# A change to a kernel

A Trainium2 kernel in raw Bass. Each change is traced through the code before it is run; then its result is given, and at the end why.

## The inputs

From the reference program:

~~~python
D_MODEL = 1024
BATCH = 1
SEQ = 512
DEPTH = 1
CHUNK = 64
EPS = 1e-6
A_HEADS = 8
A_KV_HEADS = 2
A_HEAD_DIM = 64
A_GROUP = A_HEADS // A_KV_HEADS
A_WINDOW = 128
A_WINDOW_CHUNKS = A_WINDOW // CHUNK
REL_BUCKETS = 32
REL_MAX_DIST = 128
B_HEADS = 4
B_KEY_DIM = 128
B_VAL_DIM = 128
B_CONV = 4
B_CONV_CH = 2 * B_HEADS * B_KEY_DIM + B_HEADS * B_VAL_DIM
MEM_LEN = 256
X_HEADS = 4
X_HEAD_DIM = 128
N_GROUPS = 4
EXPERTS_PER_GROUP = 8
N_EXPERTS = N_GROUPS * EXPERTS_PER_GROUP
TOP_K_IN_GROUP = 2
D_EXPERT = 256
IN_SIZES = (A_HEADS * A_HEAD_DIM, A_KV_HEADS * A_HEAD_DIM, A_KV_HEADS * A_HEAD_DIM,
            B_HEADS * B_KEY_DIM, B_HEADS * B_KEY_DIM, B_HEADS * B_VAL_DIM, B_HEADS * B_VAL_DIM,
            B_HEADS, B_HEADS, D_MODEL, D_MODEL)
IN_COLS = sum(IN_SIZES)
kernel_name = "hybrid_swa_gdn_hmoe_block"
~~~

The reference program's inputs, by name, type and shape:

~~~text
x: float32 [1, 512, 1024]
mem: float32 [1, 256, 1024]
rel_bias_table: float32 [32, 8]
norm_mix_g: float32 [1, 1024]
w_in: float32 [1, 1024, 4872]
a_sink: float32 [1, 8]
b_conv_w: float32 [1, 4, 1536]
b_A_log: float32 [1, 4]
b_dt_bias: float32 [1, 4]
b_norm_g: float32 [1, 128]
w_up_a: float32 [1, 512, 1024]
w_up_b: float32 [1, 512, 1024]
w_out: float32 [1, 1024, 1024]
norm_x_g: float32 [1, 1024]
norm_mem_g: float32 [1, 1024]
w_cq: float32 [1, 1024, 512]
w_ck: float32 [1, 1024, 512]
w_cv: float32 [1, 1024, 512]
w_co: float32 [1, 512, 1024]
norm_ffn_g: float32 [1, 1024]
w_group_router: float32 [1, 1024, 4]
b_group_router: float32 [1, 4]
w_expert_router: float32 [1, 1024, 32]
b_expert_router: float32 [1, 32]
w_exp_gate: float32 [1, 32, 1024, 256]
w_exp_up: float32 [1, 32, 1024, 256]
w_exp_down: float32 [1, 32, 256, 1024]
norm_final_g: float32 [1024]
~~~

## The kernel

This version passes the check below. Parts that the changes do not touch are left out, as marked.

~~~python
import itertools
from contextlib import ExitStack
import numpy as np
import concourse.bass as bass
from concourse import mybir
F32 = mybir.dt.float32
F32R = mybir.dt.float32r
I32 = mybir.dt.int32
ALU = mybir.AluOpType
ACT = mybir.ActivationFunctionType
AX = mybir.AxisListType.X
P = 128
# ... lines 13 to 20 left out
B_HEADS = 4
# ... lines 22 to 90 left out
def pieces_after(job):
    k = job[0]
    if k in ("kk", "tv") and job[1] % 2:
# ... lines 94 to 97 left out
def job_order():
# ... lines 99 to 109 left out
    jobs += [("ak",), ("av",)] + [("aq", j) for j in range(4)]
    def chunk_pair(a, b):
        out = []
        for kind in ("G", "kk", "tA", "qk", "tk", "tAT", "tv"):
# ... lines 114 to 119 left out
        for c in (a, b):
            out += [("u", c)] + [("o1", c)] * (c > 0) + [("S", c)] * (c < NT - 1) + [("o2", c)]
        return out
    delta = chunk_pair(0, 1) + chunk_pair(2, 3)
    pieces = [("gp", f, kk) if kk < KD - 1 else ("ga", f) for f in range(8) for kk in range(KD)]
    for job in delta:
# ... lines 126 to 131 left out
    pt = [[("pt", t, g) for g in range(4 if t else 2)] for t in range(NT)]
    jobs += sc[0] + [("gb", 0)] + sc[1] + [("gb", 1), ("gb", 2)] + pt[0] + sc[2] + [("gb", 3), ("pv", 0)]
    jobs += pt[1] + sc[3] + [("gb", 4)] + [("ty", c) for c in range(NT)] + [("pv", 1)] + pt[2] + [("gb", 5), ("pv", 2), ("gb", 6), ("gb", 7)]
    jobs += pt[3] + [("hT", "mem", t, q) for t in range(NM) for q in range(2)] + [("pv", 3)]
# ... lines 136 to 142 left out
    jobs += [("ck", 0, 0), turn[1][3], ("ck", 0, 1), ("ck", 1, 0), ("cq", 0), ("cq", 1), ("ck", 1, 1)] + [("xs", t, 0) for t in range(NT)]
    jobs += [("cq", 2), ("xp", 0, 0), ("xp", 1, 0), ("cq", 3), ("xw", 0), ("xw", 1)]
    jobs += [("xs", 0, 1), ("xs", 1, 1), ("xp", 2, 0), ("xp", 3, 0), ("xs", 2, 1), ("xw", 2), ("xw", 3), ("xp", 0, 1), ("xp", 1, 1), ("xv", 0)]
    jobs += [("xs", 3, 1), ("xp", 2, 1), ("xv", 1), ("co", 0, 0), ("xv", 2), ("co", 1, 0), ("xp", 3, 1), ("co", 0, 1), ("xv", 3)]
    turn = [[("hT", "ffn", t, q) for q in range(2)] for t in range(NT)]
    jobs += [turn[0][0], ("co", 1, 1), turn[0][1], turn[1][0], ("co", 2, 0), turn[1][1], ("rt", 0), ("co", 2, 1), ("rt", 1), ("pos", 0)]
    jobs += turn[2] + [("co", 3, 0), ("pos", 1), ("rt", 2), ("hT", "ffn", 3, 0), ("co", 3, 1), ("ra", 3), ("kr", 0), ("hT", "ffn", 3, 1), ("pos", 2), ("kr", 1), ("rt", 3)]
    jobs += [("g0", 0), ("g0", 1), ("pos", 3), ("g0", 2), ("g0", 3), ("ls",), ("gt",), ("most",)]
    return jobs
PARTIAL = ("gp", "wp", "g0", "ra", "xw")
# ... lines 153 to 159 stand in the diff
def split(job):
    return job[0] in ("conv", "z", "ak", "aq", "gp", "ga", "gb", "ua", "ub", "wp", "wo", "cq", "co")
def low_in_place(c):
    return c[0] in ("ua", "ub") or c == ("wo", 0) or (c[0] == "w_in" and (c[1] < C_BQ or c[1] >= C_GA))
def emptied_by(job):
    if job == ("g0", NT - 1):
        return "act"
    if job[0] in PARTIAL or job[0] == "kr":
        return None
    if job in COPIED_BY_DVE:
        return "dve"
    return "act" if job[0] in ON_ACT or job[:2] == ("hT", "ffn") else "dve"
def chunks_of(job):
# ... lines 173 to 177 left out
    if k == "aq":
        return [("w_in", C_AQ + 128 * (job[1] // 2))]
    if k in ("ak", "av"):
        return [("w_in", C_AK)]
    if k in ("gp", "ga"):
        return [("w_in", C_GA + 256 * (job[1] // 2))]
    if k == "gb":
# ... lines 185 to 193 left out
    if k == "cq":
        return [("cq", 256 * (job[1] // 2))]
# ... lines 196 to 198 left out
def program(nc, x, mem, rel_bias_table, norm_mix_g, w_in, a_sink, b_conv_w, b_A_log, b_dt_bias, b_norm_g,
# ... lines 200 to 206 left out
        for n, job in enumerate(j for j in jobs if emptied_by(j) == who):
            nth[job] = n + 1
    xmax_count, xsum_count, count = {}, {}, 0
    sums_after = {("xs", t, 0): [("xs", t - 1, 0)] * (t > 0) + [("xs", t, 0)] * (t == NT - 1) for t in range(NT)}
    sums_after |= {("xp", 2, 0): [("xs", 0, 1)], ("xs", 2, 1): [("xs", 1, 1), ("xs", 2, 1)], ("xs", 3, 1): [("xs", 3, 1)]}
    for job in jobs:
        if job[0] == "xs":
# ... lines 214 to 217 left out
    for job in jobs:
# ... lines 219 to 224 left out
    for job in jobs:
# ... lines 226 to 230 left out
    said = {("w_in", C_GB + 256): ("o2", NT - 1), ("ub", 0): ("cv", 0), ("cq", 0): ("wo", 1, 3), ("co", 512): ("xs", 3, 1)}
    for n in range(2, 7):
        said["w_in", C_BQ + 256 * n if n < 6 else C_BZ + 256] = ("conv", 2 * n - 3)
    for n, job in enumerate((("kk", 0), ("PX", 0, 1), ("kk", 2), ("PX", 2, 1))):
# ... lines 235 to 238 left out
    low_at = {("gb", 3) if job == ("gb", 2) else job: m for job, m in split_at.items()}
# ... lines 240 to 242 left out
    for n, job in enumerate(jobs):
        gates, routes = at["G", 0] <= n <= at["ga", 7], n >= at["ra", LAST_TILE]
        if job[0] in ("gp", "ga"):
# ... lines 246 to 252 left out
        elif job[0] in LATE_BANKS:
# ... lines 254 to 257 left out
        if job[0] in ("wp", "xw", "ra"):
            unfinished.add(bank_index[job])
        elif job[0] in ("wo", "xv") or job == ("rt", LAST_TILE):
# ... lines 261 to 267 left out
    with ExitStack() as ctx:
        def sb(name, shape, dt=F32):
            return ctx.enter_context(nc.sbuf_tensor(name, shape, dt))
        def sem(name):
            return ctx.enter_context(nc.semaphore(name))
        bank = ctx.enter_context(nc.psum_tensor("bank", [P, BANKS, 512], F32))
        xres = sb("xres", [P, NT, D])
# ... lines 275 to 306 left out
        zs = cut(NT * T, "p (i h d) -> p i h d", i=NT, h=B_HEADS)
# ... lines 308 to 311 left out
        av = cut(NT * P, "p (i t) -> p i t", i=NT)
        bias = rows[:, :, :].rearrange("p t d -> p (t d)")[:, 0:A_HEADS * A_KEYS].rearrange("p (h k) -> p h k", h=A_HEADS)
        o_flat = cut(2 * T)
        o_sb = [o_flat[:, T * c:T * c + T].rearrange("p (h l) -> p h l", h=B_HEADS) for c in range(2)]
# ... lines 316 to 318 left out
        work = {}
        work["a"] = work["w"] = cut(2 * T, "p (b h l) -> p b h l", b=2, h=B_HEADS)
        u_sb = cut(T, "p (h l) -> p h l", h=B_HEADS)
        state = cut(T, "p (h l) -> p h l", h=B_HEADS)
        xres_flat = xres[:, :, :].rearrange("p t d -> p (t d)")
        mem_rows = hT[:, 0:4, :].rearrange("p (m k) t -> p m (k t)", m=NM)
        for home, names in ((xres_flat, ("x", "at", "e", "bgk")),
                            (hT[:, :, :].rearrange("p k t -> p (k t)"), ("xt", "bv", "kd", "aqk"))):
            cut = cutter(home, KD * T)
            for name in names:
                work[name] = cut(2 * T, "p (b h l) -> p b h l", b=2, h=B_HEADS)
        work["p"] = work["e"]
        cut = cutter(rows[:, :, :].rearrange("p t d -> p (t d)"), 2 * D, A_HEADS * A_KEYS)
        diagonal, inverse, solved = cut(2 * TURN * B_HEADS), cut(P), cut(P, "p (k u r) -> p k u r", k=4, u=2)
        product = inverse.rearrange("p (k u r) -> p k u r", k=4, u=2)
        turned_rows = hT[:, :, :].rearrange("p k t -> p (k t)")[:, 0:2 * (32 * BLOCK + BLOCK)]
        o_sb += [work["bgk"][:, b] for b in range(2)]
# ... lines 336 to 339 left out
        ss_rows = [akT, av[:, :, :].rearrange("p i t -> p (i t)")]
# ... lines 341 to 368 left out
        a_log, dt_b = cut(B_HEADS), cut(B_HEADS)
# ... lines 370 to 376 left out
        rk16, neg_a, o_scale, one, neg_half = cut(16), cut(B_HEADS), cut(16), cut(1), cut(1)
# ... lines 378 to 390 left out
        before = cut(160, "p (t e) -> p t e", t=NT + 1)
# ... lines 392 to 414 left out
        def over_heads(m):
            return m.rearrange("p (o l) -> p o l", o=1).to_broadcast([P, B_HEADS, P])
        def per_head(s, c, n=P):
            return s[:, 4 * c:4 * c + 4].rearrange("p (h o) -> p h o", o=1).to_broadcast([P, B_HEADS, n])
# ... lines 419 to 429 left out
        done = sem("done")
# ... lines 431 to 442 left out
        silu_ready, sq_ready = sem("silu_ready"), sem("sq_ready")
        zth_ready, z_ready, zs_ready = sem("zth_ready"), sem("z_ready"), sem("zs_ready")
        ab_ready, ab_exp = sem("ab_ready"), sem("ab_exp")
        g_ready = sem("g_ready")
        cum_ready, cum_exp = sem("cum_ready"), sem("cum_exp")
        coef_ready = sem("coef_ready")
        diff_ready, dec_exp, dec_ready = sem("diff_ready"), sem("dec_exp"), sem("dec_ready")
# ... lines 450 to 456 stand in the diff
        merged_ready = sem("merged_ready")
        res_ready = sem("res_ready")
        grp_ready, grp_exp = sem("grp_ready"), sem("grp_exp")
        before_ready = sem("before_ready")
        oh_ready, slots_ready = sem("oh_ready"), sem("slots_ready")
        listed, list_ready, idx_ready = sem("listed"), sem("list_ready"), sem("idx_ready")
        w_rt_ready, ffn_rstd, dest_ready = sem("w_rt_ready"), sem("ffn_rstd"), sem("dest_ready")
# ... lines 464 to 480 left out
        step = {k: sem("step_" + k) for k in ("act", "dve", "pool")}
        def steps(eng, own):
# ... lines 483 to 486 left out
            def mark(ins, s=own):
                ins.then_inc(s, 1)
                count(s)
            def after(ins, s=own):
                ins.then_inc(s, 1)
                eng.wait_ge(s, count(s))
            def tell(s):
                eng.sem_inc(s, 1)
                count(s)
            return after, mark, tell, counted
        def job_done(eng, job):
            eng.wait_ge(done, at[job] + 1)
# ... lines 499 to 502 left out
        def chunk_free(eng, c):
            if c in part_of and not low_in_place(c):
                eng.wait_ge(w_lo, part_of[c] + 1)
            else:
                job_done(eng, last_use[c])
        def parts_free(eng, m):
            if before_part(m):
                job_done(eng, last_use[before_part(m)])
# ... lines 511 to 528 left out
        def half_bank(o, n):
            return o[:, 0:B_HEADS * P // 2].rearrange("p (h m b) -> p h m b", h=B_HEADS, b=LEVELS[n])
# ... lines 531 to 540 left out
        HALF = P // 2
# ... lines 542 to 551 left out
        small = [
            (cst[:, P:K_SLOT], consts[:, P:K_SLOT]), (rt[:, RT_SLOT:RT_SLOT + CAP + 2 * NT + 1], consts[:, K_SLOT:K_ALL]), (table[0:BUCKETS, :], rel_bias_table),
            (sink, everywhere(a_sink, A_HEADS)), (a_log, everywhere(b_A_log, B_HEADS)),
            (dt_b, everywhere(b_dt_bias, B_HEADS)), (gain_b, everywhere(b_norm_g, P)),
# ... lines 556 to 583 left out
        def chunk_source(c, lo):
# ... lines 585 to 590 left out
            w, width = {"w_in": (w_in, 256), "ub": (w_up_b, 512), "ck": (w_ck, 256),
                        "cv": (w_cv, 256), "cq": (w_cq, 256), "co": (w_co, 512)}[kind]
# ... lines 593 to 604 left out
        def _(sp):
# ... lines 606 to 612 left out
            for n, c in enumerate(chunks):
# ... lines 614 to 618 left out
                for v, j in itertools.product(range(2), range(2)) if interleaved(c) else []:
                    dst = chunk(c).rearrange("p (k j v c) -> p k j v c", j=2, v=2, c=HALF)[:, :, j, v, :]
                    src = w_in[0, :, c[1] + 256 * v + HALF * j:c[1] + 256 * v + HALF * j + HALF].rearrange("(k p) c -> p k c", p=P)
                    sp.dma_start(dst, src).then_inc(chunk_in[n % RING], 16)
                for lo in (0, HALF) if not interleaved(c) else []:
                    dst, src = chunk(c)[lo:lo + HALF, :].rearrange("p (k c) -> p k c", k=4 if c[0] in ("ua", "ub", "wo", "co") else 8), chunk_source(c, lo)
                    if n == 0:
                        dst, src = dst[:, 4:KD], src[:, 4:KD]
                    sp.dma_start(dst, src).then_inc(chunk_in[n % RING], 16)
                if n == RING - 1:
                    for dst, src in small:
                        sp.dma_start(dst, src).then_inc(small_in, 16)
                if n == RING + 1:
                    for dst, src in late:
                        sp.dma_start(dst, src).then_inc(late_in, 16)
                if n == place[("w_in", C_GB + 768)]:
                    job_done(sp, ("o2", NT - 1))
                    sp.dma_start(mem_rows, mem[0].rearrange("(t p) d -> p t d", p=P)).then_inc(mem_in, 16)
                if n == place[("ub", 512)]:
                    job_done(sp, ("pt", NT - 1, 3))
                    for t in range(NT):
                        sp.dma_start(xres[:, t, :], x[0, t * P:(t + 1) * P, :]).then_inc(x_in[t], 16)
                if n == place[("cq", 0)]:
# ... lines 642 to 644 left out
                if n == place[("co", 0)]:
                    job_done(sp, ("ck", 1, 1))
                    for i in range(3):
                        load_part(1, i)
            job_done(sp, ("cq", X_HEADS - 1))
# ... lines 650 to 654 left out
            job_done(sp, ("xs", NT - 1, 1))
            load_part(2, 0)
            job_done(sp, ("xv", NT - 1))
            load_part(2, 1)
            job_done(sp, ("co", NT - 1, 1))
# ... lines 660 to 701 left out
        def _(pool):
            after, _, _, _ = steps(pool, step["pool"])
            after(pool.memset(w_ab[:, :, 8:32], 0.0), cleared)
            after(pool.memset(neg_half, -0.5))
            def low_part(m):
# ... lines 707 to 711 left out
                for kk in range(0, KD, 2):
                    low, full, high = [by_row(tile)[:, kk:kk + 2, split_columns(c)] for tile in (low_of_chunk(c), chunk(c), high_of_chunk(c).bitcast(F32))]
                    after(pool.tensor_tensor(low, full, high, ALU.subtract), w_lo if kk == KD - 2 else step["pool"])
# ... lines 715 to 718 left out
            def totals(c):
                pool.wait_ge(oh_ready, 2 * c + 2)
                after(pool.tensor_tensor(before[:, c + 1, :], before[:, c, :], oh[2][:, c, :], ALU.add), before_ready)
                for j in range(2):
                    after(pool.tensor_scalar(dest_of[j][:, c, :], oh[j][:, c, :], dest_id[:, j * NT + c:j * NT + c + 1], None, ALU.mult), dest_ready if j else step["pool"])
            lead = chunk(split_chunks[0])
            pool.wait_ge(diag_ready, NT)
            for n in range(4):
                s = slice(n * CHUNK_W // 4, (n + 1) * CHUNK_W // 4)
                pool.wait_ge((lead_hi, w_hi)[n // 2], 1)
                after(pool.tensor_tensor(w_low[:, 0, s], lead[:, s], w_high[:, 0, s].bitcast(F32), ALU.subtract), w_lo if n == 3 else step["pool"])
            for t in range(NT):
                low_of_hT("mix", t)
            job_done(pool, ("hT", "mix", NT - 1, 1))
            for job in jobs:
# ... lines 734 to 749 left out
                for c in {("conv", 1): (0, 1), ("z", 1, 0): (0,), ("z", 1, 1): (1,)}.get(job, ()):
# ... lines 751 to 754 left out
                    for t in range(2):
                        after(pool.tensor_tensor(z[:, t], z[:, t], gains, ALU.mult), zs_ready if t else step["pool"])
                if job == ("aq", 0):
                    job_done(pool, ("ak",))
                    after(pool.memset(pt_prev[0:HALF, :, :], 0.0), cleared)
                if k == "G":
                    b = c % 2
                    pool.wait_ge(dec_exp, c + 1)
                    if c >= 2:
                        job_done(pool, ("tAT", c - 2))
# ... lines 765 to 770 stand in the diff
                    pr, over = prob[t][:, 2 * hp:2 * hp + 2], xstat[:, 16 * t + 12 + 2 * hp:16 * t + 14 + 2 * hp]
                    after(pool.tensor_tensor(pr, pr, over.rearrange("p (h o) -> p h o", o=1).to_broadcast([P, 2, MEM]), ALU.mult), xprob_ready)
                if k == "co" and c == 1:
                    n = 10 + job[1]
                    v, y, y2 = var[:, n:n + 1], rstd[:, n:n + 1], newton[:, n:n + 1]
                    if job[1] == LAST_TILE:
                        pool.wait_ge(squared, n + 1)
# ... lines 778 to 801 left out
            job_done(pool, ("g0", NT - 2))
# ... lines 803 to 884 left out
        def _(pe):
# ... lines 886 to 907 left out
            def emit(job):
                k, o = job[0], bank_of(job)
                oh4 = o.rearrange("p (h l) -> p h l", h=4)
# ... lines 911 to 924 left out
                if k == "hT":
                    _, phase, t, q = job
                    if phase in ("ffn", "x"):
                        job_empty(pe, ("co", t, q) if phase == "ffn" else ("wo", q, t))
                        for j in range(4):
                            ins = pe.transpose(oh4[:, j], xres[:, t, (4 * q + j) * P:(4 * q + j + 1) * P], ident)
                        return ins
                    elif phase == "mix":
                        pe.wait_ge(diag_ready, t + 1)
                        for j in range(4):
                            ins = sums(oh4[:, j], [(xres[:, t, (4 * q + j) * P:(4 * q + j + 1) * P], diag[:, t])])
                        return ins
                    pe.wait_ge(rows_ready, t + 1)
                    for j in range(4):
                        ins = pe.transpose(oh4[:, j], mem_rows[:, t, (4 * q + j) * P:(4 * q + j + 1) * P], ident)
# ... lines 940 to 1304 left out
        def _(act):
            after, _, tell, _ = steps(act, step["act"])
            def copy(o, i, s, scale=1.0):
                after(nc.scalar.activation(o, i, ACT.Copy, scale=scale), s)
            for dst, src in first:
                act.dma_start(dst, src).then_inc(first_in, 16)
            def high_part(m):
# ... lines 1312 to 1314 left out
                copy(*(by_row(tile)[:, :, split_columns(c)] for tile in (high_of_chunk(c), chunk(c))), w_hi)
            def high_of_hT(phase, t):
                if phase == "x":
                    job_done(act, ("wo", 1, t))
                for q in range(2):
                    job_empty(act, ("hT", phase, t, q))
                    copy(h_hi[:, 4 * q:4 * q + 4, t * P:(t + 1) * P], hT[:, 4 * q:4 * q + 4, t * P:(t + 1) * P], h_hi_ready[phase])
            def norm_rows(phase, tiles, source):
                base = NORM_TILES[phase]
                for t in range(tiles):
                    dst = rows[:, t % 2, :] if phase != "mem" else o_flat
                    if phase == "mix":
                        act.wait_ge(x_in[t], 16)
                    after(nc.scalar.activation(dst, source(t), ACT.Square, accum_out=squares[:, base + t:base + t + 1]), squared)
                if phase == "mix":
                    lead = chunk(split_chunks[0])
                    for half, (landed_on, n, ready) in enumerate(((lead_in, 16, lead_hi), (chunk_in[0], 32, w_hi))):
                        s = slice(half * CHUNK_W // 2, (half + 1) * CHUNK_W // 2)
                        act.wait_ge(landed_on, n)
                        copy(w_high[:, 0, s], lead[:, s], ready)
# ... lines 1335 to 1338 left out
                for t in range(tiles):
                    after(nc.scalar.activation(source(t), source(t), ACT.Copy, scale=rstd[:, base + t:base + t + 1]), rows_ready)
# ... lines 1341 to 1345 left out
            for n, job in enumerate(jobs):
                k, o = job[0], bank_of(job)
                oh4 = o.rearrange("p (h l) -> p h l", h=4)
# ... lines 1349 to 1352 left out
                if mine:
                    job_done(act, job)
                e = emptied["act"]
                if k == "o2":
                    act.wait_ge(o_raw, c + 1)
                    for h in range(B_HEADS):
                        n = 4 * c + h
                        after(nc.scalar.activation(oh4[:, h], o_sb[c][:, h], ACT.Square, accum_out=o_stat[:, n:n + 1]), e if h == 3 else step["act"])
# ... lines 1361 to 1374 left out
                if k == "conv":
# ... lines 1376 to 1378 left out
                    after(nc.scalar.activation(conv_th[:, c % 2, :], conv_y[:, c % 2, :], ACT.Tanh, scale=0.5), th_ready)
                    if 1 <= c <= 8:
                        i = c - 1
                        act.wait_ge(silu_ready, i + 1)
                        if i >= 6:
                            job_done(act, ("ss", 0))
                        after(nc.scalar.activation(conv_sq[i % 6], qkv[:, i, :], ACT.Square), sq_ready)
                if k == "ab":
# ... lines 1387 to 1391 left out
                    after(nc.scalar.activation(beta, beta, ACT.Tanh, scale=0.5), ab_exp)
                if k == "z":
                    job_done(act, job)
                    after(nc.scalar.activation(zs_of(job), o.rearrange("p (t c) -> p t c", t=2), ACT.Tanh, scale=0.5), zth_ready)
# ... lines 1396 to 1400 left out
                if k == "aq":
                    copy(aqT[:, c, :], o, e)
                if k == "ak":
                    copy(akT, o, e)
                if k == "av":
                    copy(av[:, :, :], oh4, e)
                if k in ("ga", "gb"):
                    if k == "ga" and c == 0:
                        act.wait_ge(silu_ready, 12)
                        job_done(act, ("ss", 1))
                    after(nc.scalar.activation((gate_a if k == "ga" else gate_b)[:, c, :], o, ACT.Tanh, scale=0.5), e)
# ... lines 1412 to 1419 left out
                if k == "pt":
                    g = c
                    if g < 2:
                        copy(pt_own[:, 4 * g:4 * g + 4, :], oh4, e)
                    else:
                        copy(pt_prev[HALF:P, 4 * (g - 2):4 * (g - 2) + 4, :], oh4[HALF:P], e)
                if k == "pv":
                    copy(yaT[:, :, c * P:(c + 1) * P], oh4, e)
                if k == "G":
                    act.wait_ge(diff_ready, c + 1)
                    after(nc.scalar.activation(work["e"][:, c % 2], work["e"][:, c % 2], ACT.Exp), dec_exp)
                if k == "tA":
                    act.wait_ge(a_ready, c + 1)
                    b = c % 2
                    by_column = diagonal.rearrange("p (m s) -> p s m", s=2 * B_HEADS)[:, B_HEADS * b:B_HEADS * b + B_HEADS]
# ... lines 1435 to 1440 stand in the diff
                    act.wait_ge(coef_ready, 1)
                    if c == 0:
                        act.wait_ge(zero_out, 16)
                    for name, s in (("bgk", s_bgk), ("kd", s_kd)):
                        for h in range(B_HEADS):
                            n = 4 * c + h
                            copy(work[name][:, c % 2, h], oh4[:, h], kside_ready if name == "kd" and h == 3 else step["act"], scale=s[:, n:n + 1])
                    tell(e)
                if k == "tv":
                    for h in range(B_HEADS):
                        n = 4 * c + h
                        copy(work["bv"][:, c % 2, h], oh4[:, h], v_ready if h == 3 else step["act"], scale=s_bv[:, n:n + 1])
                    tell(e)
                if k == "w":
                    copy(work["w"][:, c % 2], oh4, e, scale=-1.0)
                if k == "u":
                    copy(u_sb[:, :, :], oh4, e)
                if k == "ty":
                    copy(ybT[:, :, c * P:(c + 1) * P], oh4, e)
                if job in (("gb", 6), ("cv", 0)):
                    n, y, need = (0, yaT, ("pv", NT - 1)) if k == "cv" else (1, ybT, ("ty", NT - 1))
                    job_empty(act, need)
                    if n == 0:
                        job_done(act, ("hT", "mem", NM - 1, 1))
                    copy(y_hi[:, 4 * n:4 * n + 4, :], y, h_hi_ready["y"])
                if k == "ua":
                    act.wait_ge(merged_ready, c + 1)
                    copy(h_hi[:, c, :], gate_a[:, c, :], h_hi_ready["m"])
                if job == ("gb", 5):
# ... lines 1470 to 1478 left out
                if k == "cq":
                    copy(cqT[:, c, :], o, e, scale=float(P) ** -0.5)
                if k == "xs":
# ... lines 1482 to 1486 left out
                    for i in range(2):
                        h, so = 2 * hp + i, 16 * t
                        n = NORM_TILES["x"] + t
                        ins = nc.scalar.activation(prob[t][:, h, :], o[:, MEM * i:MEM * i + MEM], ACT.Exp, bias=xstat[:, so + 4 + h:so + 5 + h],
                                                   scale=rstd[:, n:n + 1], accum_out=xstat[:, so + 8 + h:so + 9 + h])
                        after(ins, e if i else step["act"])
                if k == "xp" and mine:
                    if job[1] >= 2:
                        job_done(act, ("xv", job[1] - 2))
                    copy(probT[job[1] % 2][:, 2 * c:2 * c + 2, :, :].rearrange("p h m t -> p (h m) t"), oh4, e)
                if k == "xv":
                    job_done(act, job)
                    copy(h_hi[:, 0:4, c * P:(c + 1) * P], oh4, h_hi_ready["ox"])
                if k == "co" and job[1] == LAST_TILE:
                    _, t, q = job
                    job_empty(act, job)
                    job_done(act, ("xv", t))
# ... lines 1504 to 1509 left out
                if job[:2] == ("hT", "ffn"):
                    _, _, t, q = job
                    copy(x_turned[t][:, 4 * q:4 * q + 4, :], oh4, e)
                    if (t, q) == (LAST_TILE, 1):
                        act.wait_ge(ffn_rstd, NT)
                        copy(normed_row[t], xres[:, t, :], hrow_ready, scale=rstd[:, 10 + t:11 + t])
                        act.dma_start(h_rows[t * P:(t + 1) * P, :], normed_row[t]).then_inc(last_hrow_out, 16)
                if k == "rt" and c < NT - 1:
                    act.wait_ge(ffn_rstd, c + 1)
                    job_done(act, job)
                    copy(x_row[c], xres[:, c, :], hrow_ready, scale=rstd[:, 10 + c:11 + c])
                if job == ("g0", NT - 1):
                    copy(first_rows, o, e)
# ... lines 1523 to 1528 left out
            def act_experts(i, count):
                for b in range(count):
                    e1, y = i * UNROLL + b + 1, b % DEEP
                    act.wait_ge(gu_done, e1)
                    nc.scalar.activation(gate_th, bank[:, 1, 0:P], ACT.Tanh, scale=0.5).then_inc(gth_ready, 1)
# ... lines 1534 to 1548 left out
            with act.If(most > CAP):
# ... lines 1550 to 1552 left out
                for r, e, n in rounds(act):
                    act.wait_ge(more_pe, n * 4 + 3)
                    nc.scalar.activation(gate_th, bank[:, 1, 0:P], ACT.Tanh, scale=0.5).then_inc(more_gth, 1)
# ... lines 1556 to 1565 left out
        def _(dve):
            after, mark, tell, counted = steps(dve, step["dve"])
            tt, ts, stt = nc.vector.tensor_tensor, nc.vector.tensor_scalar, nc.vector.scalar_tensor_tensor
            e = emptied["dve"]
            def rsqrt(o, v, n, s=None):
# ... lines 1571 to 1573 left out
                for i in range(3):
                    after(tt(tmp, o, o, ALU.mult))
                    after(stt(out=tmp, in0=tmp, scalar=-0.5, in1=v, op0=ALU.mult, op1=ALU.mult))
                    after(stt(out=o, in0=tmp, scalar=1.5, in1=o, op0=ALU.add, op1=ALU.mult), (s if i == 2 else None) or step["dve"])
# ... lines 1578 to 1595 left out
            def silu(i):
                dve.wait_ge(th_ready, i + 1)
                after(stt(out=qkv[:, i, :], in0=conv_th[:, i % 2, :], scalar=1.0, in1=conv_y[:, i % 2, :], op0=ALU.add, op1=ALU.mult), silu_ready)
# ... lines 1599 to 1606 left out
            def choose_experts(c):
# ... lines 1608 to 1612 left out
                after(stt(out=oh[2][:, c, :], in0=iota, scalar=sel_e[:, c, 1:2], in1=oh[0][:, c, :], op0=ALU.is_equal, op1=ALU.add), oh_ready)
                after(ts(oh[1][:, c, :], iota, sel_e[:, c, 1:2], None, ALU.is_equal), oh_ready)
            def invert_blocks(pair):
                after(nc.vector.tensor_copy(solved.rearrange("p k u r -> p (k u r)"), const(K_SEED)))
                dve.wait_ge(diagonal_ready, 2 * pair + 2)
                four_times = diagonal.rearrange("p (m o s) -> p m o s", o=1, s=2 * B_HEADS).to_broadcast([P, 2 * BLOCK, 4, 2 * B_HEADS])
                after(nc.vector.transpose(turned_rows[:, 0:4 * 256], four_times))
                own_block = turned_rows.rearrange("p (o u c) -> p o u c", o=1, u=2)
                for j in range(BLOCK - 1):
                    n = BLOCK - 1 - j
                    column = own_block[:, :, :, 33 * j + 1:33 * j + 1 + n].to_broadcast([P, 4, 2, n])
                    below, under = product[:, :, :, j + 1:BLOCK], solved[:, :, :, j + 1:BLOCK]
                    after(tt(below, column, solved[:, :, :, j:j + 1].to_broadcast([P, 4, 2, n]), ALU.mult))
                    after(tt(under, under, below, ALU.subtract))
                by_system = inverse.rearrange("p (s q k) -> p k q s", s=2 * B_HEADS, q=4)
                after(nc.vector.transpose(by_system, solved.rearrange("p k u r -> p (k u r)")))
                per_chunk = inverse.rearrange("p (b h o m) -> p b h o m", b=2, h=B_HEADS, o=1)
                own = cst[:, K_BLOCK:K_BLOCK + P // BLOCK].rearrange("p (o i n) -> p o i n", o=1, n=1).to_broadcast([P, B_HEADS, P // BLOCK, BLOCK])
                for b in range(2):
                    blocks = work["x"][:, b].rearrange("p h (i m) -> p h i m", m=BLOCK)
                    after(tt(blocks, per_chunk[:, b].to_broadcast([P, B_HEADS, P // BLOCK, BLOCK]), own, ALU.mult), x0_ready)
                for b in range(2):
                    after(nc.vector.transpose(work["xt"][:, b].rearrange("p h l -> p (h l)"), work["x"][:, b].rearrange("p h l -> p (h l)")))
            for job in jobs:
                k, o, c = job[0], bank_of(job), job[-1]
                oh4 = o.rearrange("p (h l) -> p h l", h=4)
# ... lines 1639 to 1644 left out
                if job == ("gb", 1):
                    job_empty(dve, ("o2", NT - 1))
# ... lines 1647 to 1652 left out
                if job in (("gb", 1), ("gb", 3)):
                    for ch, h in itertools.product((0, 1) if job[1] == 1 else (2, 3), range(B_HEADS)):
                        n = 4 * ch + h
                        ins = stt(out=zs[:, ch, h], in0=o_sb[ch][:, h], scalar=o_scale[:, n:n + 1], in1=zs[:, ch, h], op0=ALU.mult, op1=ALU.mult)
                        mark(ins) if h < 3 else after(ins, y_ready)
                if mine and k != "rt":
                    job_done(dve, job)
# ... lines 1660 to 1662 left out
                if k == "bias":
                    after(nc.vector.tensor_copy(bias_f[0:A_HEADS, :], o[0:A_HEADS, 0:BIAS_W]), biasf_ready)
                    tell(e)
                if k == "hT" and mine:
                    _, phase, t, q = job
                    dst = (memT if phase == "mem" else hT)[:, 4 * q:4 * q + 4, t * P:(t + 1) * P]
                    after(tt(dst, oh4, gcol[phase][:, 4 * q:4 * q + 4].rearrange("p (h o) -> p h o", o=1).to_broadcast([P, 4, P]), ALU.mult), e)
# ... lines 1670 to 1676 left out
                if k == "conv":
                    y = conv_y[:, c % 2, :]
                    after(ts(y, o, tap(c, 0), None, ALU.mult))
                    for s in range(1, 4):
                        ins = stt(out=y[:, s:T], in0=o[:, 0:T - s], scalar=tap(c, s), in1=y[:, s:T], op0=ALU.mult, op1=ALU.add)
# ... lines 1682 to 1685 left out
                    tell(e)
# ... lines 1687 to 1696 left out
                if k == "ab":
# ... lines 1698 to 1700 left out
                    dtb = dt_b.rearrange("p (o h) -> p o h", o=1).to_broadcast([P, NT, B_HEADS])
                    after(tt(v(g_tok), ab[:, :, 0:4], dtb, ALU.add))
                    after(ts(sp_m, g_tok, 0.0, None, ALU.max))
                    after(stt(out=sp_n, in0=sp_m, scalar=-2.0, in1=g_tok, op0=ALU.mult, op1=ALU.add))
                    after(nc.vector.tensor_copy(v(beta), ab[:, :, 4:8]), ab_ready)
                    tell(e)
                    dve.wait_ge(ab_exp, 1)
                    after(tt(sp_m, sp_m, sp_n, ALU.add))
                    na = neg_a.rearrange("p (o h) -> p o h", o=1).to_broadcast([P, NT, B_HEADS])
# ... lines 1710 to 1712 left out
                if k == "z":
                    dve.wait_ge(zth_ready, 2 * job[1] + c + 1)
                    z = zs_of(job)
                    after(stt(out=z, in0=z, scalar=1.0, in1=o.rearrange("p (t c) -> p t c", t=2), op0=ALU.add, op1=ALU.mult), z_ready)
                    tell(e)
                if k == "gcum":
# ... lines 1719 to 1721 left out
                    tell(e)
# ... lines 1723 to 1726 left out
                    after(nc.vector.tensor_copy(v(rk16), th(var[:, 16:32])))
                    after(ts(v(s_q), th(var[:, 0:16]), float(P) ** -0.5, None, ALU.mult))
                    dve.wait_ge(cum_exp, 3)
                    after(tt(s_bk, beta, rk16, ALU.mult))
                    after(tt(s_bgk, s_bk, gam, ALU.mult))
                    after(tt(s_kd, rk16, e_kd, ALU.mult))
                    after(ts(s_bv, beta, 0.5, None, ALU.mult), coef_ready)
                if k == "sc":
# ... lines 1735 to 1740 left out
                    after(stt(out=s[:, h0:h0 + 2, :], in0=o[:, 0:2 * n].rearrange("p (h k) -> p h k", h=2), scalar=float(A_DIM) ** -0.5,
# ... lines 1742 to 1746 left out
                        after(tt(stat[:, 0:8], stat[:, 0:8], sink, ALU.max))
                        after(ts(stat[:, 8:16], stat[:, 0:8], -1.0, None, ALU.mult))
                        after(tt(stat[:, 0:8], sink, stat[:, 0:8], ALU.subtract), sub_ready)
                if k == "G":
                    b = c % 2
                    dve.wait_ge(coef_ready, 1)
                    for h in range(B_HEADS):
# ... lines 1754 to 1773 stand in the diff
                    if k == "P" and width == HALF:
                        after(nc.vector.tensor_copy(work["p"][HALF:P, b, :, 0:HALF], half_bank(o, job[2])[HALF:P, :, 0]), e)
                    elif k == "P":
                        after(tt(work["p"][:, b], oh4, over_heads(const(K_LEVEL + job[2])), ALU.mult), e)
                    elif width == HALF:
                        w = columns(xt, job[2], True)[0:HALF]
                        after(tt(w, w, half_bank(o, job[2])[0:HALF], ALU.subtract), e)
                    else:
                        w = columns(xt, job[2], True)
                        after(tt(w, w, half_bank(o, job[2]), ALU.subtract))
                        if width < TURN:
                            after(nc.vector.transpose(x.rearrange("p h l -> p (h l)"), xt.rearrange("p h l -> p (h l)")), e)
                        else:
                            for lo in (0, HALF):
                                even, odd = slice(lo, lo + TURN), slice(lo + TURN, lo + HALF)
                                after(nc.vector.transpose(x[odd, :, even], xt[even, :, odd]), e if lo else step["dve"])
                if k == "o1":
                    after(tt(o_sb[c], oh4, per_head(gam, c), ALU.mult), o1_ready)
                    tell(e)
                if k == "o2":
                    job_done(dve, job)
                    if c == 0:
                        after(nc.vector.tensor_copy(o_sb[0], oh4), o_raw)
                    else:
                        after(tt(o_sb[c], o_sb[c], oh4, ALU.add), o_raw)
                if k == "S":
                    if c == 0:
                        after(nc.vector.tensor_copy(state[:, :, :], oh4), state_ready)
                    else:
                        after(tt(state[:, :, :], state[:, :, :], per_head(e_last, c), ALU.mult))
                        after(tt(state[:, :, :], state[:, :, :], oh4, ALU.add), state_ready)
                    tell(e)
                if k in ("ua", "ub"):
                    job_empty(dve, ("g" + k[1], c))
                    g = (gate_a if k == "ua" else gate_b)[:, c, :]
                    after(stt(out=g, in0=g, scalar=1.0, in1=o, op0=ALU.add, op1=ALU.mult), e)
# ... lines 1810 to 1816 left out
                if k == "wo":
# ... lines 1818 to 1820 left out
                    xs = xres[:, t, 512 * n:512 * n + 512]
                    after(stt(out=xs, in0=o, scalar=0.5, in1=xs, op0=ALU.mult, op1=ALU.add), e)
                if job in (("gb", 6), ("cv", 0)):
# ... lines 1824 to 1826 left out
                if job in COPIED_BY_DVE:
                    job_done(dve, ("xw", job[1] - 2))
                    after(nc.vector.tensor_copy(probT[job[1] % 2][:, 0:2, :, :].rearrange("p h m t -> p (h m) t"), oh4), e)
                if k == "xv":
                    dve.wait_ge(h_hi_ready["ox"], c + 1)
                    s = (slice(0, P), slice(0, 4), slice(c * P, (c + 1) * P))
                    after(tt(h_lo[s], oh4, h_hi[s].bitcast(F32), ALU.subtract), e)
# ... lines 1834 to 1840 left out
                if k == "gb" and c == 5:
                    rms(NORM_TILES["mem"], NM, rstd_ready)
                if k == "xs":
                    _, t, hp = job
                    job_done(dve, job)
# ... lines 1846 to 1852 left out
                if k == "co":
                    _, t, n = job
                    xs = xres[:, t, 512 * n:512 * n + 512]
                    after(tt(xs, xs, o, ALU.add), e)
                    if (t, n) == (LAST_TILE, 1):
                        choose_experts(t - 1)
                if k == "rt":
# ... lines 1860 to 1862 left out
                    job_done(dve, job)
                    r = rstd[:, 10 + c:11 + c]
                    after(stt(out=l_g[:, c, 0:GROUPS], in0=o[:, 0:GROUPS], scalar=r, in1=b_grp, op0=ALU.mult, op1=ALU.add))
                    after(stt(out=l_e[:, c, :], in0=o[:, GROUPS:36], scalar=r, in1=b_exp, op0=ALU.mult, op1=ALU.add))
                    tell(e)
# ... lines 1868 to 1872 left out
                    after(stt(out=le, in0=pen.rearrange("p (g o) -> p g o", o=1).to_broadcast([P, GROUPS, PER_GROUP]), scalar=BIG, in1=le, op0=ALU.mult, op1=ALU.add))
                    if c != LAST_TILE - 1:
                        choose_experts(c)
                if k == "pos":
                    after(ts(first_at[:, c, :], slot_iota, o[:, 0:1], oh[2][:, c, 0:1], ALU.is_equal, ALU.mult), first_slots)
                    for j in range(2):
                        after(stt(out=junk_e, in0=oh[j][:, c, :], scalar=1.0, in1=o[:, 0:EXPERTS], op0=ALU.mult, op1=ALU.mult, accum_out=pos_f[j][:, c:c + 1]))
                    tell(e)
                    for j in range(2):
                        after(ts(at_slot[j][:, c, :], slot_iota, pos_f[j][:, c:c + 1], None, ALU.is_equal), list_ready if j else step["dve"])
                if k == "gt":
                    by_half = lambda tile: tile.rearrange("p (h j) s -> p h j s", h=2)
                    after(tt(by_half(xgT[:, 0, :, :]), o.rearrange("p (j h s) -> p h j s", j=4, h=2), by_half(first_gain_slots), ALU.mult), turned_sb)
                    tell(e)
                if k == "ls":
                    after(ts(junk_e[0:CAP, :], o[0:CAP, 0:EXPERTS], float(T - PAD), -float(T), ALU.is_ge, ALU.mult))
                    after(stt(out=idx_all[0:CAP, :], in0=o[0:CAP, 0:EXPERTS], scalar=float(PAD), in1=junk_e[0:CAP, :], op0=ALU.add, op1=ALU.add), idx_ready)
                    after(ts(y_all, o[:, 0:EXPERTS], 2.0, half_id, ALU.mult, ALU.add), idx_ready)
                    tell(e)
                if k == "most":
# ... lines 1893 to 1897 left out
                    for j in range(2):
                        after(stt(out=slot_f[j], in0=pos_f[j], scalar=float(EXPERTS), in1=sel_e[:, :, j], op0=ALU.mult, op1=ALU.add))
# ... lines 1900 to 1902 left out
                    tell(e)
# ... lines 1904 to 1919 left out
            def dve_experts(i, count):
                for b in range(count):
# ... lines 1922 to 1928 left out
                    nc.vector.scalar_tensor_tensor(out=gated, in0=gate_th, scalar=1.0, in1=bank[:, 1, 0:P], op0=ALU.add, op1=ALU.mult).then_inc(step["dve"], 1)
                    dve.wait_ge(step["dve"], e1 + counted[step["dve"].name])
# ... lines 1931 to 1937 left out
            counted[step["dve"].name] += EXPERTS
# ... lines 1939 to 1991 left out
~~~

## The check

Each version is built for the chip and then run in the instruction-level simulator with its race detector on. The run must end, and the outputs must be finite and agree with the reference within bounds. A version can fail by a data race, a semaphore race, a deadlock, NaN or inf, wrong values, a read of memory that it has not written, or a refusal by the build. The simulator fills memory that was never written with NaN and refuses most reads of bytes that still belong to an earlier tile. The race detector takes semaphore waits and drains, with what follows from them, as order. Queue order serves between TensorE's matmuls and transposes, except in the row-tile case below; on another engine it does not order a compute instruction's write after an earlier compute instruction's read, whatever the distance. It also counts as data races, when nothing orders them, two engines on one PSUM bank and 32-partition quadrant, reads included; two matmuls from different row tiles of one tiling mode into one bank and quadrant; and two Pool instructions in which different Q7 cores both read or both write the same 16 partitions, the cores being counted from each operand's start partition. A wait on an engine's compute instruction covers its earlier compute instructions. Most reads of SBUF or PSUM bytes last written under another tensor's name are refused, padding included.

## Change 1, to the kernel above

~~~diff
--- before.py
+++ after.py
@@ -153,7 +153,7 @@
 LATE_BANKS = {"g0": 0, "gt": 0, "ls": 3, "most": 4, "kr": 6}
 EXP_AT = {("sc", 0, 3): 0, ("sc", 1, 3): 1, ("sc", 3, 0): 2, ("pt", 2, 3): 3}
 SOFTMAX_AT = {("gb", 1): 0, ("sc", 2, 0): 1, ("sc", 3, 0): 2, ("gb", 5): 3}
-ON_ACT = {"o2", "tAT", "tk", "tv", "w", "u", "ty", "ga", "gb", "pt", "pv", "aq", "ak", "av", "cq", "xs", "xp"}
+ON_ACT = {"o2", "qk", "tAT", "tk", "tv", "w", "u", "ty", "ga", "gb", "pt", "pv", "aq", "ak", "av", "cq", "xs", "xp"}
 COPIED_BY_DVE = (("xp", 2, 0), ("xp", 3, 0))
 LAST_TILE = NT - 1
 X_POOL = 2
@@ -450,7 +450,7 @@
         ap_ready = sem("ap_ready")
         a_ready = sem("a_ready")
         diagonal_ready, x0_ready = sem("diagonal_ready"), sem("x0_ready")
-        aqk_ready, kside_ready, v_ready = sem("aqk_ready"), sem("kside_ready"), sem("v_ready")
+        scored, aqk_ready, kside_ready, v_ready = sem("scored"), sem("aqk_ready"), sem("kside_ready"), sem("v_ready")
         o1_ready, o_raw, y_ready, state_ready = sem("o1_ready"), sem("o_raw"), sem("y_ready"), sem("state_ready")
         sub_ready, p_exp, sum_ready, prob_ready = sem("sub_ready"), sem("p_exp"), sem("sum_ready"), sem("prob_ready")
         xmax_ready, xprob_ready = sem("xmax_ready"), sem("xprob_ready")
@@ -765,6 +765,10 @@
                     after(pool.tensor_tensor(work["a"][:, b], work["e"][:, b], over_heads(const(K_STRICT)), ALU.mult), dec_ready)
                     for own in range(2) if b else ():
                         after(pool.tensor_tensor(work["e"][:, own], work["e"][:, own], over_heads(const(K_INCL)), ALU.mult), dec_ready)
+                if k == "qk":
+                    pool.wait_ge(scored, c + 1)
+                    scores = work["aqk"][:, c % 2]
+                    after(pool.tensor_tensor(scores, scores, work["e"][:, c % 2], ALU.mult), aqk_ready)
                 if k == "xs":
                     _, t, hp = job
                     pool.wait_ge(xmax_ready, xsum_count[job])
@@ -1435,6 +1439,13 @@
                     for lo in range(0, P, TURN):
                         own = slice(lo, lo + TURN)
                         copy(by_column[own], work["a"][own, b, :, own], diagonal_ready if lo == P - TURN else step["act"])
+                if k == "qk":
+                    if c >= 2:
+                        job_done(act, ("o2", c - 2))
+                    for h in range(B_HEADS):
+                        n = 4 * c + h
+                        copy(work["aqk"][:, c % 2, h], oh4[:, h], scored if h == 3 else step["act"], scale=rk16[:, n:n + 1])
+                    tell(e)
                 if k == "tAT":
                     copy(work["at"][:, c % 2], oh4, e)
                 if k == "tk":
@@ -1754,20 +1765,20 @@
                         ins = ts(work["e"][:, b, h], oh4[:, h], g_cum[:, 4 * c + h:4 * c + h + 1], 0.0, ALU.subtract, ALU.min)
                         mark(ins) if h < 3 else after(ins, diff_ready)
                     tell(e)
-                if k in ("kk", "qk"):
-                    b, dst, dec = c % 2, *(("x", "a") if k == "kk" else ("aqk", "e"))
-                    dve.wait_ge(dec_ready, 4 * (c // 2) + b + (1 if k == "kk" else 3))
+                if k == "kk":
+                    b = c % 2
+                    dve.wait_ge(dec_ready, 4 * (c // 2) + b + 1)
                     for h in range(B_HEADS):
-                        ins = stt(out=work[dst][:, b, h], in0=oh4[:, h], scalar=rk16[:, 4 * c + h:4 * c + h + 1], in1=work[dec][:, b, h], op0=ALU.mult, op1=ALU.mult)
-                        mark(ins) if h < 3 else after(ins, ap_ready if k == "kk" else aqk_ready)
+                        ins = stt(out=work["x"][:, b, h], in0=oh4[:, h], scalar=rk16[:, 4 * c + h:4 * c + h + 1], in1=work["a"][:, b, h], op0=ALU.mult, op1=ALU.mult)
+                        mark(ins) if h < 3 else after(ins, ap_ready)
                     tell(e)
-                    if k == "qk" and b:
-                        invert_blocks(c // 2)
                 if k == "tA":
                     for h in range(B_HEADS):
                         ins = stt(out=work["a"][:, c % 2, h], in0=oh4[:, h], scalar=s_bk[:, 4 * c + h:4 * c + h + 1], in1=ident, op0=ALU.mult, op1=ALU.subtract)
                         mark(ins) if h < 3 else after(ins, a_ready)
                     tell(e)
+                    if c % 2:
+                        invert_blocks(c // 2)
                 if k in ("P", "PX"):
                     b, width = job[1] % 2, LEVELS[job[2]]
                     x, xt = work["x"][:, b], work["xt"][:, b]
~~~

### Trace

1. The hunks in order.
- `ON_ACT` gains "qk": `emptied_by(("qk", c))` becomes "act", which renumbers `nth` for both engines.
- A new semaphore `scored`.
- Pool gains a "qk" step: wait on `scored`, then multiply `work["aqk"]` in place by `work["e"]`, counted on `aqk_ready`.
- ACT gains a "qk" step: for c >= 2 a wait on o2(c-2), four scaled copies from the PSUM bank into `work["aqk"]`, the last one counted on `scored`, then `tell(e)`.
- DVE loses "qk" together with its `dec_ready` wait and its `aqk_ready` increment. `invert_blocks` moves from after qk of the odd chunk to after tA of the odd chunk.

2. Bank emptying. ACT ends its step with `tell(e)`, once per job, and its four copies go through `after`, so each has completed before the tell. DVE no longer tells for qk. Both `nth` tables are made from `emptied_by`, so the counts shift together: one ACT tell more and one DVE tell less per chunk. ACT reads `oh4` after `job_done(act, job)` under `if mine`; the line that sets `mine` is left out. Nothing printed disagrees.

3. Does ACT see `rk16` before using it as a scale? DVE writes it with `after(nc.vector.tensor_copy(v(rk16), ...))` in the cumulative-gate work, ahead of `coef_ready`. DVE at G runs `dve.wait_ge(coef_ready, 1)` and later increments `diff_ready`. ACT at G runs `act.wait_ge(diff_ready, c + 1)`, and G stands ahead of "qk" in the kinds tuple. That wait covers DVE's earlier instructions. The operand is `rk16[:, n:n + 1]`, a [P, 1] column with n = 0..3 for c = 0 and 12..15 for c = 3, a legal ACTIVATE scale.

4. `aqk` reuse. For c = 2, ACT waits for o2(0) and writes slot 0; for c = 3, o2(1) and slot 1. Pool's earlier in-place product on the slot precedes `aqk_ready`. The consumer's wait is in left-out PE lines, but its reads lie under o2's `done`. `scored` rises to 1, 2, 3, 4 and Pool waits for c + 1. `aqk_ready` still rises once per chunk. Pool touches SBUF only: ACT moved the scores out of PSUM first, as the Trainium skill's PSUM page requires of GpSimd.

5. Moved `invert_blocks`. For pair 0, DVE finishes tA(1), increments `a_ready` to 2 and tells the bank before it runs `dve.wait_ge(diagonal_ready, 2)`. ACT at tA(0) and tA(1) waits for `a_ready` 1 and 2 and supplies those two increments. So ACT needs nothing DVE does after the wait, and no cycle forms. For pair 1 the values are 4 and 4.

6. Does the earlier inversion destroy a live buffer? It writes `turned_rows`, which covers `xt`, and `work["x"]`. DVE wrote `x` in kk, and the tA bank it then scales into `work["a"]` is finished by `job_done(dve, ("tA", 1))`, which covers PE's reads for that job and all before it. With BLOCK = 16 (256 / 8 = 32 = 2 * BLOCK), the transpose fills 1024 columns, exactly `xt`. The largest column read is 528 + 33 * 14 + 1 = 991, so `bv` is not read. This move closes.

7. The other operand of Pool's product is `work["e"][:, c % 2]`. Who writes those bytes next? `work["p"] = work["e"]`: the same bytes under the same tensor. At a "P" job DVE writes `work["p"][:, b]`, either its quarter `[HALF:P, b, :, 0:HALF]` or all of it. Before the change, DVE read `e` at qk itself with `after`, and so had the read complete before P. Now Pool reads it. Is P's write ordered after that read?

8. Follow pair 0, b = 0. Pool: wait for `scored` 1, read `e[:, 0]`, write `aqk[:, 0]`, increment `aqk_ready` to 1. DVE: tA(0), tA(1), then `invert_blocks(0)`, which waits for `diagonal_ready` from ACT. Then comes the first P job: `job_done(dve, job)`, the P branch and the write. No DVE line printed on this path waits for `aqk_ready`, and none waits for `step["pool"]`. The former `dve.wait_ge(dec_ready, 4 * (c // 2) + b + 3)` went with the qk block. The kk wait that remains reaches only 1 and 2, so Pool's K_INCL writes of `e` (counts 3 and 4) are not covered by it either.

9. Can an order come through another engine? P waits for `done` from PE. ACT, after posting `scored`, does not wait for Pool's product in tk, tAT or tv: tk waits for `coef_ready` and `zero_out`, and the others copy. The bank of qk is released by ACT's tell, which precedes Pool's product, so bank reuse carries nothing about it. `x0_ready` comes from DVE itself. `aqk` is the score operand of the outputs o1/o2, which `chunk_pair` places after the solve, so a wait on `aqk_ready` there is too late for P. PE's lines for P are left out; the inputs of the P branch as printed are `x`, `at` and `xt`, not `aqk`.

10. Could a later Pool instruction awaited by PE carry it? Pool's `low_part` work increments `w_lo`, and the tuple `("kk", 0), ("PX", 0, 1), ("kk", 2), ("PX", 2, 1)` suggests its places in this stretch; the loop body is left out. A part at kk(0) precedes Pool's qk product and so does not cover it, though it may cover the K_INCL writes. A part at PX(0, 1) lies after the level-0 P jobs. The printed lines show no edge in between.

11. In time the inversion has about forty DVE instructions, so Pool would normally finish first and values would come out right. Between two engines the detector takes only waits and drains, with what follows from them, as order, so elapsed time closes nothing.

12. Weighing. Counts, the new scale, the in-place product, `aqk` reuse and the moved inversion all close. The open place is Pool's read of `work["e"]` against DVE's write of `work["p"]`, the same SBUF bytes, with the DVE wait that used to stand there removed. It should recur for both slots in both pairs. A wait for `aqk_ready` hidden in PE's left-out lines ahead of P would be an escape. The forecast is a data race, reported at the first P job.

Verdict before the run: it fails with a data race (chance of passing: 10 in 100).

### Result

The version failed with a data race.

~~~text
RaceCondition: Single-core race (core 0)
WRITE(xres) without proper synchronization with prior op READ(xres) which is Pool instruction #80, but this WRITE is only synchronized with Pool instructions through #79.
Prior Instruction I-673 :  PL TensorTensor wait:S[scored]>=1 out=[dt.float32@hT_set+3072:[[4096, 128], [1, 512]]] in=[dt.float32@hT_set+3072:[[4096, 128], [1, 512]], dt.float32@xres_set+2048:[[4096, 128], [1, 512]]] op=AluOpType.mult  update:S[aqk_ready]++1
Current Instruction I-8193 : DVE TensorTensor wait:S[done]>=71 out=[dt.float32@xres_set+2048:[[4096, 128], [1, 512]]] in=[dt.float32@bank_set+1024:[[4096, 128], [1, 512]], dt.float32@cst_set+640:[[1740, 128], [0, 4], [1, 128]]] op=AluOpType.mult  update:S[emptied_dve]++1
~~~

## Trying a fix

Steps 7 and 8 found this. The message's prior read is Pool's `scores` product of slot 0, instruction #80, reading `xres_set+2048` (`work["e"][:, 0]`). The current write is DVE's P write of `work["p"][:, 0]`, covered only through Pool #79. DVE needs `aqk_ready` at `c + 1` before each slot's P writes.

~~~diff
--- before.py
+++ after.py
@@ -1782,4 +1782,6 @@
                 if k in ("P", "PX"):
                     b, width = job[1] % 2, LEVELS[job[2]]
+                    if k == "P":
+                        dve.wait_ge(aqk_ready, job[1] + 1)
                     x, xt = work["x"][:, b], work["xt"][:, b]
                     if k == "P" and width == HALF:
~~~

Each P write now follows Pool's completed product for its chunk, in both slots and both pairs; the later G writes on DVE follow as well. Pool reaches qk before P in job order and needs only ACT's `scored`, so no cycle appears. Pool's increments of `aqk_ready` are ordered among themselves, so none races with the new wait. The left-out PE lines and a fault hidden behind the first remain the risk. Chance of passing: 86 in 100.

The patched version passed the check.

The pass confirms that `aqk_ready` at `job[1] + 1` orders the P writes after Pool's product; the patched version was not run on a chip. The patch cures the fault and keeps the change. It gives up the overlap of that product with DVE's work from the chunk's first P job on; for the P write itself the shared bytes forbid that overlap. The wait stands at every P job, though the first per chunk suffices; a wait right after `invert_blocks` would also come before P, but holds DVE earlier.

## Why change 1 failed

The deciding rule is the check's: only waits and drains, with what follows from them, order two engines. The Trainium skill's architecture page also calls unsynchronised access to the same memory a real hazard, so on a chip the values could come out wrong. Before the change DVE read `work["e"]` itself at qk through `after`, so its own completed read came before P.

The trace in hindsight. The forecast was right, and by the real cause. Steps 7 and 8 decided it: the alias of `p` and `e`, then the missing DVE wait on `aqk_ready`.

One sentence of step 9 is false: it gives `x`, `at` and `xt` as the inputs of the P branch as printed. That branch reads the PSUM bank and, at full width, a constant; `at` does not occur in it, and PE's operands for P are left out. The forecast does not rest on it. Step 9 also says that ACT's tell precedes Pool's product, but nothing orders those two: `scored` is raised by the copy before the tell. The tell waits for no Pool instruction, so bank reuse still carries no order after the product. That o1 reads `aqk`, also in step 9, is not shown either: the printed reuse wait names only o2.

The first result settles the doubt of steps 9 and 10 about PE's left-out lines: no order through PE covers the product. It also settles whether the K_INCL writes were covered. They come before the product on Pool, so the order that DVE had through the instruction before it includes them.

Step 4 rests on left-out PE lines for the consumer's wait. Step 10 guesses at where `low_part` runs. Step 11's finishing order is an estimate, not run. Step 12's recurrence in the other slot and pair is not shown by the message, though the patched version's wait covers every chunk.

To carry over. When a step that reads a buffer moves to another engine, look up every name sharing those bytes and check that waits or drains, directly or through another engine, order the next write after the new reader's read; the old engine's own completed read no longer serves.
